# A change to a kernel

A Trainium2 kernel in raw Bass. Each change is traced through the code before it is run; then its result is given, and at the end why.

## The inputs

From the reference program:

~~~python
D_MODEL = 1024
BATCH = 1
SEQ = 512
DEPTH = 1
D_RNN = 1024
RNN_BLOCKS = 16
RNN_BLOCK_DIM = D_RNN // RNN_BLOCKS
CONV_WIDTH = 4
LRU_C = 8.0
N_HEADS = 16
HEAD_DIM = 64
N_KV_GROUPS = 4
HEADS_PER_GROUP = N_HEADS // N_KV_GROUPS
Q_DIM = N_HEADS * HEAD_DIM
KV_DIM = N_KV_GROUPS * HEAD_DIM
CMP_BLOCK = 32
CMP_STRIDE = 16
CMP_HIDDEN = 256
SEL_BLOCK = 64
SEL_TOPN = 16
WINDOW = 512
Q_BLOCK = 128
SEL_Q_CHUNK = 32
ROPE_THETA = 10000.0
FORCE_BONUS = 1e4
NEG_INF = -1e30
N_GROUPS = 4
EXPERTS_PER_GROUP = 4
N_EXPERTS = N_GROUPS * EXPERTS_PER_GROUP
TOP_K_IN_GROUP = 2
D_EXPERT = 512
EPS = 1e-6
IN_DIM = 2 * D_RNN + Q_DIM + 6 * KV_DIM + 3 * N_HEADS + 2 * D_MODEL
kernel_name = "hybrid_rglru_nsa_hiermoe"
~~~

The reference program's inputs, by name, type and shape:

~~~text
x: float32 [1, 512, 1024]
norm1_g: float32 [1, 1024]
w_in: float32 [1, 1024, 6704]
conv_w: float32 [1, 4, 1024]
conv_b: float32 [1, 1024]
lru_wa: float32 [1, 16, 64, 64]
lru_ba: float32 [1, 1024]
lru_wi: float32 [1, 16, 64, 64]
lru_bi: float32 [1, 1024]
lru_lambda: float32 [1, 1024]
w_rnn_out: float32 [1, 1024, 1024]
cmpk_pos: float32 [1, 32, 64]
cmpk_w1: float32 [1, 2048, 256]
cmpk_b1: float32 [1, 256]
cmpk_w2: float32 [1, 256, 64]
cmpk_b2: float32 [1, 64]
cmpv_pos: float32 [1, 32, 64]
cmpv_w1: float32 [1, 2048, 256]
cmpv_b1: float32 [1, 256]
cmpv_w2: float32 [1, 256, 64]
cmpv_b2: float32 [1, 64]
w_nsa_out: float32 [1, 1024, 1024]
w_mix_out: float32 [1, 1024, 1024]
norm2_g: float32 [1, 1024]
router_group_w: float32 [1, 1024, 4]
router_group_b: float32 [1, 4]
router_expert_w: float32 [1, 4, 1024, 4]
router_expert_b: float32 [1, 4, 4]
expert_w_gate: float32 [1, 16, 1024, 512]
expert_w_up: float32 [1, 16, 1024, 512]
expert_w_down: float32 [1, 16, 512, 1024]
final_norm_g: float32 [1024]
~~~

## The kernel

This version passes the check below. Parts that the changes do not touch are left out, as marked.

~~~python
from contextlib import ExitStack
import concourse.bass as bass
from concourse import mybir
F32 = mybir.dt.float32
F32R = mybir.dt.float32r
BF16 = mybir.dt.bfloat16
I32 = mybir.dt.int32
U32 = mybir.dt.uint32
ALU = mybir.AluOpType
ACT = mybir.ActivationFunctionType
AX_X = mybir.AxisListType.X
P = 128
SEQ = 512
D = 1024
KC = D // P
NT = SEQ // P
NF = D // P
HEADS = 16
GROUPS = 4
HPG = HEADS // GROUPS
HD = 64
KVD = GROUPS * HD
CONV = 4
CMP_BLOCK, CMP_STRIDE, CMP_HIDDEN = 32, 16, 256
NCMP = (SEQ - CMP_BLOCK) // CMP_STRIDE + 1
NG, EPG = 4, 4
NE = NG * EPG
DE = 512
EPS = 1e-6
# ... lines 30 to 35 left out
C_KC, C_VC, C_KS, C_VS, C_KW, C_VW = (3072 + KVD * j for j in range(6))
C_NG = C_VW + KVD
C_MG = C_NG + 3 * HEADS
K_ID, K_ROT, K_IOTA = 0, P, 2 * P
# ... lines 40 to 48 left out
V_G1, V_CONVW, V_CONVB, V_BA, V_BI, V_LAM = 0, 8, 40, 48, 56, 64
V_KB1, V_VB1, V_KB2, V_POSK, V_POSV, V_END = 72, 74, 76, 77, 93, 109
RAW = 2
SLOTS = 6
SLOT = 2048
XW = SEQ + CONV - 1
# ... lines 55 to 61 stand in the diff
def attention_steps():
    steps = [("cs", 0), ("s", 0), ("ct", 0)]
    for u in range(UNITS):
# ... lines 65 to 72 left out
def psum_plan():
    uses = []
    def take(name, bank=None):
        uses.append((name, len(uses) % 8 if bank is None else bank))
# ... lines 77 to 87 left out
    for f in range(NF):
        take(("gr", f))
        if f == 1:
            for j in range(NF):
                take(("ra", j))
                take(("ri", j))
# ... lines 94 to 107 stand in the diff
        take(name)
    for f in range(NF):
        take(("ya", f))
# ... lines 111 to 141 left out
    for name, bank in uses:
# ... lines 143 to 145 left out
def build_layer(nc, const, const_b, x, norm1_g, w_in, conv_w, conv_b, lru_wa, lru_ba, lru_wi, lru_bi,
# ... lines 147 to 151 left out
    order = weight_stream()
    slot_no = {name: n for n, name in enumerate(order)}
    h2_dram = nc.dram_tensor("h2_rows", (SEQ, D), F32, kind="Internal").ap()
    ye_dram = nc.dram_tensor("choice_rows", (2 * SEQ + 2, D), F32, kind="Internal").ap()
    with ExitStack() as ctx:
        def sb(name, shape, dt=F32):
            return ctx.enter_context(nc.sbuf_tensor(name, shape, dt))
        def sem(name):
            return ctx.enter_context(nc.semaphore(name))
# ... lines 161 to 170 left out
        reg_c, reg_c_r = region("region_c", 8216 + 4096)
        reg_d, reg_d_r = region("region_d", 4096)
# ... lines 173 to 175 left out
        values = sb("values", [P, 2, NT, KVD])
        consts = sb("consts", [P, K_END])
        consts_b = sb("consts_b", [P, B_END], BF16)
        ones_b = sb("ones_b", [P, P], BF16)
# ... lines 180 to 186 stand in the diff
        ones_row = sb("ones_row", [1, NCMP])
        routerw = sb("router_w", [P, KC, NG + NE])
        rbias = sb("router_bias", [P, NG + NE])
        chosen_b = sb("choice_onehots", [P, 2 * NT * 3 * NE], BF16)
        onehot_b = sb("expert_onehot", [P, NT, NE], BF16)
        slot_tok = sb("slot_token", [P, PASSES * NE + 2], U32)
# ... lines 193 to 197 left out
        def tiles(region, lo, n, width=SEQ):
            return region[:, lo:lo + n * width].rearrange("p (f t) -> p f t", f=n)
        ring = ring_flat[:].rearrange("p (s n) -> p s n", s=SLOTS)
        w_split = ring_r[:, RAW * SLOT:].rearrange("p (b h n) -> p b h n", b=2, h=2)
        w_plain = ring_flat[:, RAW * SLOT:].rearrange("p (b h n) -> p b h n", b=2, h=2)
        hT = (tiles(reg_h_r, 0, KC), tiles(reg_k_r, 0, KC))
# ... lines 204 to 209 left out
        junk = reg_c[:, 4120:4120 + D]
        gh = tiles(reg_g, 0, NF)
        gh_split = (tiles(reg_h_r, 0, NF), tiles(reg_g_r, 0, NF))
        lru_w = tiles(reg_q, 0, 2 * NF, P)
        q = tiles(reg_q, 0, NF)
        keys = reg_k[:].rearrange("p (b g t) -> p b g t", b=2, g=GROUPS)
# ... lines 216 to 222 stand in the diff
        kcmp = tiles(reg_d, 2560, GROUPS, NCMP)
        kcmp_t = reg_d[:, 2688:2688 + 124]
        vcmp = tiles(reg_d, 2816, GROUPS, HD)
        cprobsT = tiles(reg_g, 0, GROUPS)
# ... lines 227 to 229 left out
        x2 = tiles(reg_k, 0, NT, D)
# ... lines 231 to 240 left out
        gf_row = reg_g[:, 0:D]
        ident = consts[:, K_ID:K_ID + P]
        rot = consts[:, K_ROT:K_ROT + P]
        cos = consts[:, K_COS:K_COS + SEQ]
        sin = consts[:, K_SIN:K_SIN + SEQ]
        ident_b = consts_b[:, B_ID:B_ID + P]
        causal_b = consts_b[:, B_CAUSAL:B_CAUSAL + P]
        upper_b = consts_b[:, B_UPPER:B_UPPER + P]
# ... lines 249 to 260 stand in the diff
        att_fac = small[:, 96:104].rearrange("p (b h) -> p b h", b=2)
        cmax = small[:, 104:120].rearrange("p (b h) -> p b h", b=2)
        csum = small[:, 120:136].rearrange("p (b h) -> p b h", b=2)
        comb = small[:, 136:144].rearrange("p (i k) -> p i k", i=NT)
        rank_r = small[:, 144:152].rearrange("p (i k) -> p i k", i=NT)
        ssq2, rstd2, ssq3, rstd3 = (small[:, 160 + 4 * j:164 + 4 * j] for j in range(4))
# ... lines 267 to 296 left out
        iota4 = consts[:, K_IOTAE:K_IOTAE + 4][:, None, :].to_broadcast([P, NT, 4])
        row_parts = consts[:, K_ROWS:K_END].rearrange("p (k v i) -> p k v i", k=2, v=2)
        iota_slot = consts[:, K_IOTA:K_IOTA + P]
        w_ready = [sem(f"w_ready{s}") for s in range(SLOTS)]
        psum_full = [sem(f"psum_full{b}") for b in range(8)]
        psum_free = [sem(f"psum_free{b}") for b in range(8)]
# ... lines 303 to 308 stand in the diff
        x_ready = [sem(f"x_ready{i}") for i in range(NT)]
        const_ready = sem("const_ready")
        masks_ready = sem("masks_ready")
        masks_done = sem("masks_done")
        vec_ready = sem("vec_ready")
        lru_w_zero = sem("lru_w_zero")
        lru_w_ready = sem("lru_w_ready")
        small_w_ready = sem("small_w_ready")
# ... lines 317 to 342 left out
        row_ready = sem("row_ready")
# ... lines 344 to 373 left out
        tok_ready = [sem(f"tok_ready{b}") for b in range(4)]
        tok_used = sem("tok_used")
        sq3_done = sem("sq3_done")
# ... lines 377 to 382 stand in the diff
        def full(eng, *use):
            b, k = plan[use]
            eng.wait_ge(psum_full[b], k)
        def freed(eng, *use):
            b, k = plan[use]
            eng.wait_ge(psum_free[b], k)
        def claim(eng, *use):
            b, k = plan[use]
            if k > 1:
                eng.wait_ge(psum_free[b], k - 1)
        def bank(*use):
            return psum[:, plan[use][0], :]
        def free_of(*use):
            return psum_free[plan[use][0]]
        def full_of(*use):
            return psum_full[plan[use][0]]
        def loads(ring_slot, n):
            return sum(2 if order[k][0] == "v" else 1 for k in range(ring_slot, n, RAW))
        def loaded(eng, n):
            eng.wait_ge(w_ready[n % RAW], loads(n % RAW, n + 1) * 16)
        last_read = {}
        for n in range(4):
            for kind in ("xr", "gr", "q", "ya", "yb"):
                last_read[(kind, n)] = (kind, 2 * n + 1)
        last_read[("mo", 1)], last_read[("mo", 3)] = ("mo", 0, NT - 1), ("mo", 1, NT - 1)
# ... lines 408 to 413 stand in the diff
            last_read[("w1" + kind, 1)] = ("hid" + kind, 1)
        half_read = [("v", 0), ("w1k", 0), ("w1v", 0), ("mo", 0), ("mo", 2)]
        def piece_read(eng, n):
            kind, j = order[n]
            if (kind, j) in half_read:
                eng.wait_ge(first_half_read, half_read.index((kind, j)) + 1)
            else:
                full(eng, *last_read[order[n]])
        def split_weights(eng, n):
# ... lines 423 to 430 stand in the diff
                    eng.activation(w_plain[:, n % 2, 0, half], raw[:, half], ACT.Copy).then_inc(split_hi, 1)
                else:
                    eng.tensor_copy(w_plain[:, n % 2, 0, half], raw[:, half]).then_inc(split_lo, 1)
            elif scalar:
                eng.activation(hi, raw, ACT.Copy).then_inc(split_hi, 1)
            else:
                eng.wait_ge(split_hi, n + 1)
                eng.tensor_tensor(lo, raw, hi.bitcast(F32), ALU.subtract).then_inc(split_lo, 1)
        def cols(src, c0, width):
            return src[0][:, c0:c0 + width].rearrange("(k p) n -> p k n", p=P)
        expert_src = [(expert_w_gate, 0), (expert_w_gate, 1), (expert_w_up, 0), (expert_w_up, 1),
                      (expert_w_down, 0), (expert_w_down, 1)]
        def expert_piece(e, j):
            w, half = expert_src[j]
            kc, n = (4, DE) if j < 4 else (2, D)
            src = w[0].rearrange("e (a k p) n -> (e a) p k n", a=2, p=P)
            dst = ring[:, j, :].rearrange("p (k n) -> p k n", k=kc)
            return dst[:, None], src[bass.ds(e * 2 + half, 1)].rearrange("e p k n -> p e k n")
        def arrived(eng, t, m):
            fills = loads(m, len(order)) if m < RAW else 0
            eng.wait_ge(w_ready[m], (t + (1 if m < 4 else 0) + fills) * 16)
        def used(eng, t, m, last=False):
            eng.wait_ge(piece_used[m % 3], t * 2 + (1 if m < 3 or last else 2))
        def take_high(act, t, m, last=False):
# ... lines 455 to 462 left out
            act.activation(expert_w[:, m % 3, 0, :], ring[:, m, :], ACT.Copy).then_inc(expert_hi, 1)
        def low(m, part):
            hi, lo = expert_w[:, m % 3, 0, part], expert_w[:, m % 3, 1, part]
            return lo, ring[:, m, part], hi.bitcast(F32), ALU.subtract
        def high_taken(eng, t, m, last=False):
            eng.wait_ge(expert_hi, t * 6 + (m - 3 if last else m + 1))
        @block.sync
# ... lines 470 to 496 stand in the diff
                    sp.dma_start(w2v[:], cmpv_w2[0].rearrange("(k p) n -> p k n", p=P)).then_inc(small_w_ready, 16)
                    sp.dma_start(vb2row[:], cmpv_b2).then_inc(small_w_ready, 16)
                    sp.dma_start(routerw[:, :, 0:NG], router_group_w[0].rearrange("(k p) n -> p k n", p=P))\
                        .then_inc(small_w_ready, 16)
                    for g in range(NG):
                        sp.dma_start(routerw[:, :, NG + g * EPG:NG + (g + 1) * EPG],
                                      router_expert_w[0, g].rearrange("(k p) n -> p k n", p=P)).then_inc(small_w_ready, 16)
                    sp.dma_start(rbias[:, 0:NG], router_group_b.to_broadcast([P, NG])).then_inc(small_w_ready, 16)
                    sp.dma_start(rbias[:, NG:], router_expert_b.rearrange("a g e -> a (g e)").to_broadcast([P, NE]))\
                        .then_inc(small_w_ready, 16)
                if n >= RAW:
# ... lines 508 to 514 stand in the diff
                elif kind == "mo":
                    dst = ring[:, n % RAW, :].rearrange("p (k n) -> p k n", k=4)
                    rows = slice(512 * (j % 2), 512 * (j % 2) + 512)
                    src = w_mix_out[0][rows, 512 * (j // 2):512 * (j // 2) + 512].rearrange("(k p) n -> p k n", p=P)
                elif kind == "v":
                    dst = ring[:, n % RAW, :].rearrange("p (k b n) -> p k b n", k=4, b=2)
                    for b, c in enumerate((C_VS, C_VW)):
                        src = w_in[0][512 * j:512 * j + 512, c:c + KVD].rearrange("(k p) n -> p k n", p=P)
                        sp.dma_start(dst[:, :, b, :], src).then_inc(w_ready[n % RAW], 16)
                    continue
                else:
                    w1 = cmpk_w1 if kind == "w1k" else cmpv_w1
                    src = w1[0][1024 * j:1024 * j + 1024, :].rearrange("(k p) n -> p k n", p=P)
                sp.dma_start(dst, src).then_inc(w_ready[n % RAW], 16)
            sp.wait_ge(split_hi, len(order))
            sp.wait_ge(split_lo, len(order))
            for j in range(SLOTS):
                if j >= RAW:
                    piece_read(sp, len(order) - 2 + (j - RAW) // 2)
                dst, src = expert_piece(0, j)
                sp.dma_start(dst, src).then_inc(w_ready[j], 16)
            def load(e, j, t):
                sp.wait_ge(expert_lo, t * 6 + (j + 1))
                sp.sem_inc(passed_wait, 1)
                if j >= 4:
                    sp.wait_ge(expert_lo_pool, t * 2 + (j - 3))
                    sp.sem_inc(passed_wait, 1)
                dst, src = expert_piece(e, j)
                sp.dma_start(dst, src).then_inc(w_ready[j], 16)
            for j in range(4):
                load(1, j, 0)
            sp.wait_ge(route_done, 1)
            pairs = sp.value_load(last_pair[0:1, 0:1], min_val=PAIRS - 1, max_val=PASSES * PAIRS - 1)
            with sp.Fori(1, pairs * 2 + 1) as t:
                for j in range(4):
                    load((t + 1) & (NE - 1), j, t)
                for j in (4, 5):
                    load(t & (NE - 1), j, t)
# ... lines 553 to 559 stand in the diff
        def _(pool):
            count = [0]
            def step(ins):
# ... lines 563 to 567 left out
            pool.memset(xr[:, :, 0:CONV - 1], 0.0).then_inc(pool_const, 1)
# ... lines 569 to 576 left out
            for f in range(NF):
# ... lines 578 to 581 left out
                pool.tensor_tensor(q[:, f, :], q[:, f, :], tmp[:, f % 2, :], ALU.add).then_inc(rope_done, 1)
            for b, kind in enumerate(("ks", "kw")):
                for j in range(2):
                    n = NF + 2 * b + j
                    t, raw = tmp[:, n % 2, :], raw_keys[:, b, j, :]
                    freed(pool, kind, j)
                    full(pool, kind + "rot", j)
                    step(pool.tensor_tensor(raw, raw, cos, ALU.mult))
                    freed(pool, kind + "rot", j)
                    full(pool, "kw", 1)
# ... lines 592 to 598 stand in the diff
                i = u // 8
                n = (i + 1) * P
                pool.wait_ge(fac_done, u + 1)
                pool.tensor_tensor(probs[:, u % 2, :, 0:n], probs[:, u % 2, :, 0:n],
                                   att_fac[:, u % 2, :, None].to_broadcast([P, HPG, n]),
# ... lines 604 to 634 left out
            def lows(t, last=False):
                for m in (4, 5):
                    high_taken(pool, t, m, last)
                    pool.sem_inc(passed_wait, 1)
                    pool.tensor_tensor(*low(m, slice(SLOT // 2, SLOT))).then_inc(expert_lo_pool, 1)
# ... lines 640 to 660 left out
                scatter(n * 2 + 1, n, 1)
            gather(pairs * 2 + 1, pairs, 1)
            lows(pairs * 2 + 1)
# ... lines 664 to 673 stand in the diff
            def step(ins):
                count[0] += 1
                ins.then_inc(act_step, 1)
# ... lines 677 to 692 left out
            act.activation(lt[1], lt[0], ACT.Exp, scale=-1.0).then_inc(lam_exp, 1)
            for f in range(NF):
                full(act, "xr", f)
                act.activation(xr[:, f, CONV - 1:], bank("xr", f), ACT.Copy).then_inc(free_of("xr", f), 1)
                if f % 2:
                    split_weights(act, f // 2 + 2)
            for f in range(NF):
                full(act, "gr", f)
                act.activation(gh[:, f, :], bank("gr", f), ACT.Gelu_apprx_tanh).then_inc(free_of("gr", f), 1)
# ... lines 702 to 706 left out
                for j in range(NF):
                    full(act, "ra", j)
                    act.activation(ga[:, j, :], bank("ra", j), ACT.Sigmoid, bias=vcol[:, V_BA + j:V_BA + j + 1])\
                        .then_inc(free_of("ra", j), 1)
                    full(act, "ri", j)
                    act.activation(gi[:, j, :], bank("ri", j), ACT.Sigmoid, bias=vcol[:, V_BI + j:V_BI + j + 1])\
                        .then_inc(free_of("ri", j), 1)
                    freed(act, "ra", j)
                    act.activation(ga[:, j, :], ga[:, j, :], ACT.Tanh, scale=lru_c[:, j:j + 1]).then_inc(tanh_done, 1)
            for f in range(NF):
                full(act, "q", f)
                act.activation(q[:, f, :], bank("q", f), ACT.Copy).then_inc(free_of("q", f), 1)
                if f % 2:
                    split_weights(act, f // 2 + 10)
                if f != 3:
                    continue
                for j in range(NF):
                    act.wait_ge(lru_a_done, j + 1)
# ... lines 725 to 757 stand in the diff
                    full(act, kind, j)
                    act.activation(raw_keys[:, b, j, :], bank(kind, j), ACT.Copy).then_inc(free_of(kind, j), 1)
                split_weights(act, slot_no[("ya", b)])
            full(act, "kcmp")
            act.activation(kcmp_t, bank("kcmp")[:, 0:124], ACT.Identity, bias=vcol[:, V_KB2:V_KB2 + 1])\
                .then_inc(free_of("kcmp"), 1)
            for f in range(NF):
                act.wait_ge(lru_done, f + 1)
                act.activation(gh_split[0][:, f, :], gh[:, f, :], ACT.Copy).then_inc(act_hi, 1)
# ... lines 767 to 775 left out
            def first_transposes(u):
                for kb in range(min(u // 8 + 1, 2)):
                    full(act, "t", u, kb)
                    act.activation(probsT[:, kb, :], bank("t", u, kb), ACT.Copy).then_inc(free_of("t", u, kb), 1)
            for kind, u in attention_steps():
# ... lines 781 to 785 left out
                elif kind == "s":
# ... lines 787 to 792 left out
                    for h in range(HPG):
                        full(act, "s", u, h)
                        act.activation(probs[:, u % 2, h, 0:n], bank("s", u, h)[:, 0:n], ACT.Exp, scale=SCALE,
                                       bias=att_neg[:, u % 2, h:h + 1], accum_out=att_sum[:, u % 2, h:h + 1])\
                            .then_inc(free_of("s", u, h), 1)
                elif kind == "pv":
# ... lines 799 to 801 left out
                    if u % 2:
# ... lines 803 to 805 left out
                        ps = bank("o", o)[0:HD, :].rearrange("p (c h t) -> p c h t", c=2, h=2)
                        act.activation(oT[0:HD, 2 * g:2 * g + 2, i * P:(i + 1) * P], ps[:, :, 0, :], ACT.Copy)
                        act.activation(oT[HD:P, 2 * g:2 * g + 2, i * P:(i + 1) * P], ps[:, :, 1, :], ACT.Copy)\
                            .then_inc(free_of("o", o), 1)
            full(act, "o", UNITS // 2 - 1)
            for f in range(NF):
                if f % 2 == 0:
                    freed(act, "o", UNITS // 2 - 4 + f // 2)
                act.activation(oT_split[0][:, f, :], oT[:, f, :], ACT.Copy).then_inc(act_hi, 1)
            full(act, "s", UNITS - 1, HPG - 1)
            act.dma_start(x2, x[0].rearrange("(i p) n -> p i n", p=P)).then_inc(x2_ready, 16)
            act.dma_start(g_row, norm2_g.to_broadcast([P, D])).then_inc(row_ready, 16)
            for n in range(2):
                split_weights(act, slot_no[("yb", 2)] + n)
            for f in range(NF):
                act.wait_ge(mix_done, f + 1)
                act.activation(mix_split[0][:, f, :], mg[:, f, :], ACT.Copy).then_inc(act_hi, 1)
# ... lines 823 to 835 left out
            for k in range(1, KC, 2):
                full(act, "h2T", k)
                act.activation(h2T[:, k, :], bank("h2T", k), ACT.Copy).then_inc(free_of("h2T", k), 1)
# ... lines 839 to 851 left out
            def rows_out(e, q, b, last=False):
                used(act, e + 1, 5, last)
                act.wait_ge(y_stored[b], q * 16 + 16)
                act.activation(y_sb[:, b, 0:512], psum[:, 5, :], ACT.Copy).then_inc(y_a, 1)
# ... lines 856 to 893 left out
            for n in range(2 * NT):
# ... lines 895 to 897 left out
                act.dma_start(y_tok[:, n % 4, :], ye_dram[k * SEQ + i * P:k * SEQ + (i + 1) * P, :])\
                    .then_inc(tok_ready[n % 4], 16)
            act.dma_start(gf_row, final_norm_g[None, :].to_broadcast([P, D])).then_inc(row_ready, 16)
            for i in range(NT):
# ... lines 902 to 907 stand in the diff
        def _(dve):
            count = [0]
            def step(ins):
# ... lines 911 to 922 left out
            dve.tensor_copy(vcol[:, 0:V_END], bank("vec")[:, 0:V_END]).then_inc(free_of("vec"), 1)
            freed(dve, "vec")
            split_weights(dve, 0)
            for k in range(KC):
                dve.wait_ge(hT_hi_done, k + 1)
                dve.scalar_tensor_tensor(hT[1][:, k, :], bank("hT", k), vcol[:, V_G1 + k:V_G1 + k + 1],
                                         hT[0][:, k, :].bitcast(F32), ALU.mult, ALU.subtract)\
                    .then_inc(free_of("hT", k), 1)
# ... lines 931 to 944 left out
            dve.tensor_tensor(lru_c, lt[4], lt[1], ALU.add).then_inc(lru_c_done, 1)
# ... lines 946 to 977 left out
            def rotated(n):
# ... lines 979 to 982 left out
                dve.tensor_tensor(tmp[:, n % 2, :], bank(kind + "rot", f), sin, ALU.mult)\
                    .then_inc(free_of(kind + "rot", f), 1)
# ... lines 985 to 1001 left out
            split_weights(dve, 14)
            split_weights(dve, 15)
            for i in range(NT):
# ... lines 1005 to 1020 stand in the diff
                rotated(NF + 2 * b + 1)
            for f in range(NF):
                dve.wait_ge(act_hi, f + 1)
# ... lines 1024 to 1027 left out
            dve.tensor_copy(vcmp[0:NCMP], bank("vcmp")[0:NCMP, 0:KVD].rearrange("p (g d) -> p g d", g=GROUPS))\
                .then_inc(free_of("vcmp"), 1)
# ... lines 1030 to 1037 left out
            dve.tensor_tensor(kcmp, kc_t, tmp[:, 0, 0:124].rearrange("p (g n) -> p g n", g=GROUPS), ALU.add)\
                .then_inc(free_of("kcmprot"), 1)
            for f in range(NF):
                full(dve, "ya", f)
                freed(dve, "mg", f)
# ... lines 1043 to 1049 stand in the diff
                for b in range(2):
                    full(dve, "cs", i, b)
                    ps = bank("cs", i, b)[:, 0:8 * NCMP].rearrange("p (h n) -> p h n", h=8)
                    if i >= 2:
                        full(dve, "ct", GROUPS * (i - 1) - 1)
                    step(dve.tensor_reduce(cmax[:, b, :], ps, AX_X, ALU.max))
                    dve.tensor_tensor(cp[:, b], ps, cmax[:, b, :, None].to_broadcast([P, 8, NCMP]),
                                      ALU.subtract).then_inc(free_of("cs", i, b), 1)
# ... lines 1058 to 1066 left out
            for kind, u in attention_steps():
# ... lines 1068 to 1071 left out
                elif kind == "s":
                    if u:
# ... lines 1074 to 1077 left out
                        c0 = (1 + v % 2) * HEADS + (v // 2) % GROUPS * HPG
# ... lines 1079 to 1085 left out
                elif kind == "ct":
# ... lines 1087 to 1089 left out
                    dve.tensor_copy(cprobsT[0:NCMP, u % GROUPS, :], bank("ct", u)[0:NCMP, :])\
                        .then_inc(free_of("ct", u), 1)
                else:
                    if u == UNITS - 1:
# ... lines 1094 to 1096 left out
                        c0 = (1 + u % 2) * HEADS + (u // 2) % GROUPS * HPG
                        dve.tensor_tensor(att_fac[:, u % 2, :], att_fac[:, u % 2, :], ng[:, u // 8, c0:c0 + HPG],
                                          ALU.mult).then_inc(fac_done, 1)
                    for kb in range(2, u // 8 + 1):
                        full(dve, "t", u, kb)
                        dve.tensor_copy(probsT[:, kb, :], bank("t", u, kb)).then_inc(free_of("t", u, kb), 1)
# ... lines 1103 to 1112 left out
            for f in range(NF):
                full(dve, "yb", f)
                step(dve.tensor_tensor(mg[:, NF + f, :], mg[:, NF + f, :], bank("yb", f), ALU.mult))
                dve.sem_inc(free_of("yb", f), 1)
                dve.tensor_tensor(mg[:, f, :], mg[:, f, :], mg[:, NF + f, :], ALU.add).then_inc(mix_done, 1)
# ... lines 1118 to 1123 left out
            dve.wait_ge(row_ready, 16)
            split_weights(dve, slot_no[("mo", 2)])
            split_weights(dve, slot_no[("mo", 3)])
            def residual(half, i):
                full(dve, "mo", half, i)
                o = x2[:, i, 512 * half:512 * half + 512]
                dve.tensor_tensor(o, o, bank("mo", half, i), ALU.add).then_inc(free_of("mo", half, i), 1)
# ... lines 1131 to 1215 left out
            def take_low(t, m, last=False):
                high_taken(dve, t, m, last)
                dve.tensor_tensor(*low(m, slice(0, SLOT if m < 4 else SLOT // 2))).then_inc(expert_lo, 1)
# ... lines 1219 to 1222 left out
            def rows_out(e, q, b, last=False):
                used(dve, e + 1, 5, last)
                dve.wait_ge(y_stored[b], q * 16 + 16)
                dve.tensor_copy(y_sb[:, b, 512:D], psum[:, 6, :]).then_inc(y_d, 1)
# ... lines 1227 to 1253 left out
                expert_step(n * 2 + 1, n, 0)
                expert_step(n * 2 + 2, n, 1)
            expert_step(pairs * 2 + 1, pairs, 0, last=True)
# ... lines 1257 to 1262 stand in the diff
                    dve.wait_ge(tok_ready[n % 4], 16 * (n // 4 + 1))
# ... lines 1264 to 1275 stand in the diff
        @block.tensor
        def _(pe):
            pe.wait_ge(const_ready, 16)
            pe.wait_ge(vec_ready, 16 * 12)
            pe.transpose(bank("vec")[:, 0:V_END], vrow[0:V_END, :], ident[0:V_END, 0:V_END])\
                .then_inc(full_of("vec"), 1)
            for k in range(KC):
                claim(pe, "hT", k)
            for i in range(NT):
                pe.wait_ge(h_done, i + 1)
                for k in range(KC):
                    ins = pe.transpose(bank("hT", k)[:, i * P:(i + 1) * P], h_sb[:, i, k * P:(k + 1) * P], ident)
                    if i == NT - 1:
                        ins.then_inc(full_of("hT", k), 1)
            for k in range(KC):
                freed(pe, "hT", k)
            def split(n):
                pe.wait_ge(split_hi, n + 1)
                pe.wait_ge(split_lo, n + 1)
                return [w_split[:, n % 2, h, :].rearrange("p (k n) -> p k n", k=KC) for h in range(2)]
            def product(o, lhs, rhs, start, stop):
                pe.matmul(o, lhs[0], rhs[0], start=start, stop=False)
                pe.matmul(o, lhs[0], rhs[1], start=False, stop=False)
                return pe.matmul(o, lhs[1], rhs[0], start=False, stop=stop)
# ... lines 1300 to 1305 stand in the diff
                        pe.wait_ge(act_lo, counted - NF + k + 1)
                    ins = product(bank(kind, f), [v[:, k, (f % 2) * P:(f % 2 + 1) * P] for v in w],
                                  [v[:, k, :] for v in rhs], k == 0, k == KC - 1)
                ins.then_inc(full_of(kind, f), 1)
            def rotation(kind, f):
                freed(pe, kind, f)
                claim(pe, kind + "rot", f)
                raw = q[:, f, :] if kind == "q" else raw_keys[:, int(kind == "kw"), f, :]
                pe.matmul(bank(kind + "rot", f), rot, raw, start=True, stop=True)\
                    .then_inc(full_of(kind + "rot", f), 1)
# ... lines 1316 to 1323 left out
            for f in range(NF):
# ... lines 1325 to 1328 left out
                for j in range(NF):
                    pe.wait_ge(conv_done, j + 1)
                    for m, kind in enumerate(("ra", "ri")):
                        claim(pe, kind, j)
                        pe.matmul(bank(kind, j), lru_w[:, m * NF + j, :], xc[:, j, :], start=True, stop=True)\
                            .then_inc(full_of(kind, j), 1)
            with_rotation("q", NF)
            def half_products(use, n, i, lhs):
# ... lines 1337 to 1343 left out
                if j:
                    ins.then_inc(full_of(*use, i), 1)
                elif i == NT - 1:
                    ins.then_inc(first_half_read, 1)
            def token_products(use, first, lhs):
                for n in (first, first + 1):
                    split(n)
# ... lines 1351 to 1373 stand in the diff
                    n = slot_no[("w1" + kind, h)]
# ... lines 1375 to 1392 stand in the diff
                            ins.then_inc(first_half_read, 1)
            with_rotation("ks", 2)
            with_rotation("kw", 2)
# ... lines 1396 to 1401 stand in the diff
            ins.then_inc(full_of("kcmp"), 1)
            claim(pe, "vcmp")
            for g in range(GROUPS):
                o = bank("vcmp")[0:NCMP, g * HD:(g + 1) * HD]
# ... lines 1406 to 1408 left out
            ins.then_inc(full_of("vcmp"), 1)
            freed(pe, "kcmp")
            claim(pe, "kcmprot")
            pe.matmul(bank("kcmprot")[:, 0:124], rot, kcmp_t, start=True, stop=True).then_inc(full_of("kcmprot"), 1)
            for f in range(NF):
                features("ya", f, gh_split, NF)
            def scores(u):
                i, g, branch = u // 8, (u // 2) % GROUPS, u % 2
                for h in range(HPG):
# ... lines 1418 to 1420 left out
                    pe.matmul(bank("s", u, h)[:, 0:(i + 1) * P], q[half, 2 * g + h // 2, i * P:(i + 1) * P],
                              keys[half, branch, g, 0:(i + 1) * P], start=False, stop=True,
                              skip_group_check=True).then_inc(full_of("s", u, h), 1)
# ... lines 1424 to 1428 left out
            def compressed_scores(i):
                for b in range(2):
# ... lines 1431 to 1437 left out
                    ins.then_inc(full_of("cs", i, b), 1)
            def compressed_transposed(o):
# ... lines 1440 to 1445 left out
                ins.then_inc(full_of("ct", o), 1)
            def weighted_values(u):
# ... lines 1448 to 1454 left out
                for kb in range(i + 2):
                    if kb <= i:
# ... lines 1457 to 1460 left out
                        ins.then_inc(full_of("t", u, kb), 1)
                    if kb:
# ... lines 1463 to 1466 left out
                        if last:
                            ins.then_inc(full_of("o", u // 2), 1)
# ... lines 1469 to 1614 left out
~~~

## The check

Each version is built for the chip and then run in the instruction-level simulator with its race detector on. The run must end, and the outputs must be finite and agree with the reference within bounds. A version can fail by a data race, a semaphore race, a deadlock, NaN or inf, wrong values, a read of memory that it has not written, or a refusal by the build. The simulator fills memory that was never written with NaN and refuses most reads of bytes that still belong to an earlier tile.

## Change 1, to the kernel above

~~~diff
--- before.py
+++ after.py
@@ -55,7 +55,7 @@
 UNITS = NT * GROUPS * 2
 def weight_stream():
     order = [("xr", n) for n in range(4)] + [("gr", n) for n in range(4)] + [("q", n) for n in range(4)]
-    order += [("v", 0), ("v", 1)] + [("mg", n) for n in range(8)]
+    order += [("v", 0), ("v", 1), ("ng", 0)] + [("mg", n) for n in range(8)]
     order += [("kc", 0), ("vc", 0), ("w1k", 0), ("w1k", 1), ("w1v", 0), ("w1v", 1), ("ks", 0), ("kw", 0)]
     order += [("ya", n) for n in range(4)] + [("yb", n) for n in range(4)] + [("mo", n) for n in range(4)]
     return order
@@ -94,14 +94,16 @@
     with_rotation("q", NF)
     for i in range(NT):
         take(("v", i))
-    take(("ng",))
+    take(("ng", 0))
     for f in range(2 * NF):
         take(("mg", f))
+        if f == 7:
+            take(("ngT",))
     for name in (("kc", 0), ("kc", 1), ("vc", 0), ("vc", 1)):
         take(name)
     for kind in ("k", "v"):
-        for name in (("bias" + kind, 0), ("bias" + kind, 1), ("hid" + kind, 0), ("hid" + kind, 1)):
-            take(name)
+        take(("hid" + kind, 0))
+        take(("hid" + kind, 1))
     with_rotation("ks", 2)
     with_rotation("kw", 2)
     for name in (("kcmp",), ("vcmp",), ("kcmprot",)):
@@ -180,7 +182,6 @@
         tmp = sb("tmp", [P, 2, SEQ])
         vcol = sb("vector_columns", [P, P])
         small = sb("small", [P, 192])
-        w_ng = sb("w_branch_gates", [P, KC, 3 * HEADS])
         w2k = sb("cmpk_w2", [P, 2, P])
         w2v = sb("cmpv_w2", [P, 2, HD])
         vb2row = sb("cmpv_b2_row", [1, HD])
@@ -216,7 +217,8 @@
         mg = tiles(reg_c, 0, 2 * NF)
         mix_split = (tiles(reg_d_r, 0, NF), tiles(reg_c_r, 0, NF))
         raw_keys = reg_c[:, 8216:8216 + 4 * SEQ].rearrange("p (b j t) -> p b j t", b=2, j=2)
-        kvc = reg_c[:, 8216:].rearrange("p (b g t) -> p b g t", b=2, g=GROUPS)
+        kv_even = reg_d[:, 0:2048].rearrange("p (b g t) -> p b g t", b=2, g=GROUPS)
+        kv_placed = reg_c[:, 8216:].rearrange("p (b h m j) -> p b h m j", b=2, h=2, j=8)
         probs = reg_c[:, 8216:].rearrange("p (b h t) -> p b h t", b=2, h=HPG)
         probsT = tiles(reg_d, 0, NT)
         hid = reg_d[:, 2048:2048 + 4 * 124].rearrange("p (b c n) -> p b c n", b=2, c=2)
@@ -249,12 +251,12 @@
         cmpmask_b = consts_b[:, B_CMPMASK:B_END].rearrange("p (i n) -> p i n", i=NT)
         vrow = tmp[:, 0, 0:P]
         masks = tmp[:, 1, 0:B_END]
+        ngT = reg_d[0:3 * HEADS, 2048:2048 + SEQ]
         ng = reg_d[:, 3072:3072 + NT * 48].rearrange("p (i c) -> p i c", i=NT)
         ssq, rstd = small[:, 0:4], small[:, 4:8]
         expo = small[:, 8:12]
         lru_c = small[:, 16:24]
         lt = [small[:, 24 + 8 * j:32 + 8 * j] for j in range(5)]
-        posbias = small[:, 64:68]
         att_max = small[:, 72:80].rearrange("p (b h) -> p b h", b=2)
         att_neg = small[:, 80:88].rearrange("p (b h) -> p b h", b=2)
         att_sum = small[:, 88:96].rearrange("p (b h) -> p b h", b=2)
@@ -303,6 +305,7 @@
         split_hi = sem("split_hi")
         split_lo = sem("split_lo")
         first_half_read = sem("first_half_read")
+        placed = sem("placed")
         act_hi = sem("act_hi")
         act_lo = sem("act_lo")
         mix_done = sem("mix_done")
@@ -377,6 +380,8 @@
         var3_done = sem("var3_done")
         rstd3_done = sem("rstd3_done")
         out_done = sem("out_done")
+        out_done_pool = sem("out_done_pool")
+        scaled3 = sem("scaled3")
         stored = sem("stored")
         passed_wait = sem("passed_wait")
         block = ctx.enter_context(nc.Block())
@@ -408,6 +413,7 @@
         last_read[("v", 1)] = ("v", NT - 1)
         for n in range(8):
             last_read[("mg", n)] = ("mg", 2 * n + 1)
+        last_read[("ng", 0)] = ("ng", 0)
         for kind in ("ks", "kw", "kc", "vc"):
             last_read[(kind, 0)] = (kind, 1)
         for kind in ("k", "v"):
@@ -423,8 +429,9 @@
             loaded(eng, n)
             if n >= 2:
                 piece_read(eng, n - 2)
-            raw, scalar = ring[:, n % RAW, :], eng is nc.scalar
-            hi, lo = w_split[:, n % 2, 0, :], w_split[:, n % 2, 1, :]
+            width = slice(0, SLOT // 2 if order[n][0] == "ng" else SLOT)
+            raw, scalar = ring[:, n % RAW, width], eng is nc.scalar
+            hi, lo = w_split[:, n % 2, 0, width], w_split[:, n % 2, 1, width]
             if order[n][0] in ("w1k", "w1v"):
                 half = slice(0, SLOT // 2) if scalar else slice(SLOT // 2, SLOT)
                 if scalar:
@@ -470,27 +477,25 @@
         def _(sp):
             c0 = {"xr": C_XR, "gr": C_GR, "q": C_Q, "ks": C_KS, "kw": C_KW, "mg": C_MG, "kc": C_KC, "vc": C_VC}
             sp.dma_start(consts[:], const).then_inc(const_ready, 16)
+            rows = [(V_G1, norm1_g), (V_CONVB, conv_b), (V_BA, lru_ba), (V_BI, lru_bi), (V_LAM, lru_lambda),
+                    (V_KB1, cmpk_b1), (V_VB1, cmpv_b1)]
+            for r, v in rows:
+                n = v.shape[1] // P
+                sp.dma_start(vrow[r:r + n, :], v[0].rearrange("(a n) -> a n", n=P)).then_inc(vec_ready, 16)
+            sp.dma_start(vrow[V_CONVW:V_CONVW + CONV * NF, :],
+                          conv_w[0].rearrange("w (a n) -> (w a) n", n=P)).then_inc(vec_ready, 16)
+            for r, v in ((V_POSK, cmpk_pos), (V_POSV, cmpv_pos)):
+                sp.dma_start(vrow[r:r + 16, :], v[0].rearrange("(a b) n -> a (b n)", b=2)).then_inc(vec_ready, 16)
+            for h in range(2):
+                sp.dma_start(vrow[V_KB2:V_KB2 + 1, h * HD:(h + 1) * HD], cmpk_b2).then_inc(vec_ready, 16)
             for n, (kind, j) in enumerate(order):
                 if n == RAW:
                     sp.dma_start(masks, const_b).then_inc(masks_ready, 16)
-                    rows = [(V_G1, norm1_g), (V_CONVB, conv_b), (V_BA, lru_ba), (V_BI, lru_bi), (V_LAM, lru_lambda),
-                            (V_KB1, cmpk_b1), (V_VB1, cmpv_b1)]
-                    for r, v in rows:
-                        n = v.shape[1] // P
-                        sp.dma_start(vrow[r:r + n, :], v[0].rearrange("(a n) -> a n", n=P)).then_inc(vec_ready, 16)
-                    sp.dma_start(vrow[V_CONVW:V_CONVW + CONV * NF, :],
-                                  conv_w[0].rearrange("w (a n) -> (w a) n", n=P)).then_inc(vec_ready, 16)
-                    for r, v in ((V_POSK, cmpk_pos), (V_POSV, cmpv_pos)):
-                        sp.dma_start(vrow[r:r + 16, :], v[0].rearrange("(a b) n -> a (b n)", b=2)).then_inc(vec_ready, 16)
-                    for h in range(2):
-                        sp.dma_start(vrow[V_KB2:V_KB2 + 1, h * HD:(h + 1) * HD], cmpk_b2).then_inc(vec_ready, 16)
                     sp.wait_ge(lru_w_zero, 1)
                     for m, w in enumerate((lru_wa, lru_wi)):
                         for h in range(2):
                             sp.dma_start(lru_w[h * HD:(h + 1) * HD, m * NF:(m + 1) * NF, h * HD:(h + 1) * HD],
                                           w[0].rearrange("(f two) i j -> two i f j", two=2)[h]).then_inc(lru_w_ready, 16)
-                    sp.dma_start(w_ng[:], w_in[0][:, C_NG:C_NG + 3 * HEADS].rearrange("(k p) n -> p k n", p=P))\
-                        .then_inc(small_w_ready, 16)
                     for h in range(2):
                         sp.dma_start(w2k[:, :, h * HD:(h + 1) * HD], cmpk_w2[0].rearrange("(k p) n -> p k n", p=P))\
                             .then_inc(small_w_ready, 16)
@@ -508,7 +513,10 @@
                     sp.wait_ge(split_hi, n - RAW + 1)
                     sp.wait_ge(split_lo, n - RAW + 1)
                 dst = ring[:, n % RAW, :].rearrange("p (k n) -> p k n", k=8)
-                if kind in c0:
+                if kind == "ng":
+                    dst = ring[:, n % RAW, 0:SLOT // 2].rearrange("p (k n) -> p k n", k=8)
+                    src = cols(w_in, C_NG, P)
+                elif kind in c0:
                     src = cols(w_in, c0[kind] + 256 * j, 256)
                 elif kind in ("ya", "yb"):
                     src = cols({"ya": w_rnn_out, "yb": w_nsa_out}[kind], 256 * j, 256)
@@ -553,7 +561,10 @@
             for j in (4, 5):
                 load(NE - 1, j, pairs * 2 + 1)
             for i in range(NT):
-                sp.wait_ge(out_done, i + 1)
+                if i < 2:
+                    sp.wait_ge(out_done_pool, i + 1)
+                else:
+                    sp.wait_ge(out_done, i - 1)
                 sp.dma_start(out[0][i * P:(i + 1) * P, :], x2[:, i, :]).then_inc(stored, 16)
             sp.wait_ge(stored, 16 * NT)
         @block.gpsimd
@@ -592,7 +603,7 @@
                     step(pool.tensor_tensor(keys[HD:P, b, 2 * j + 1, :], raw[HD:P], t[HD:P], ALU.add))
                     pool.tensor_tensor(keys[0:HD, b, 2 * j, :], raw[0:HD], t[0:HD], ALU.add).then_inc(rope_done, 1)
             for i in range(1):
-                freed(pool, "ng")
+                freed(pool, "ngT")
                 pool.tensor_scalar(ng[:, i, 0:HEADS], ng[:, i, 0:HEADS], consts[:, K_VALID:K_VALID + 1], None,
                                    ALU.mult).then_inc(ng_done, 1)
             for u in range(UNITS):
@@ -664,10 +675,20 @@
             scatter(pairs * 2, pairs, 0)
             lows(pairs * 2 + 2, last=True)
             scatter(pairs * 2 + 1, pairs, 1)
-            for i in range(NT):
+            def root3(i):
                 pool.wait_ge(var3_done, i + 1)
                 pool.tensor_tensor(rstd3[:, i:i + 1], ssq3[:, i:i + 1], expo[:, 0:1], ALU.pow)\
                     .then_inc(rstd3_done, 1)
+            def gain3(i):
+                pool.wait_ge(scaled3, i + 1)
+                pool.tensor_tensor(x2[:, i, :], x2[:, i, :], gf_row, ALU.mult).then_inc(out_done_pool, 1)
+            pool.wait_ge(row_ready, 32)
+            root3(0)
+            gain3(0)
+            root3(1)
+            root3(2)
+            gain3(1)
+            root3(3)
         @block.scalar
         def _(act):
             count = [0]
@@ -725,33 +746,32 @@
                     act.activation(ga[:, j, :], ga[:, j, :], ACT.Sqrt).then_inc(sqrt_done, 1)
             split_weights(act, 14)
             split_weights(act, 15)
+            split_weights(act, 16)
             act.wait_ge(lru_done, NF)
-            full(act, "ng")
-            act.activation(ng, bank("ng")[:, 0:NT * 48].rearrange("p (i c) -> p i c", i=NT), ACT.Sigmoid)\
-                .then_inc(free_of("ng"), 1)
+            full(act, "ng", 0)
+            act.activation(ngT, bank("ng", 0)[0:3 * HEADS, :], ACT.Sigmoid).then_inc(free_of("ng", 0), 1)
             for f in range(2 * NF):
                 full(act, "mg", f)
                 act.activation(mg[:, f, :], bank("mg", f), ACT.Sigmoid).then_inc(free_of("mg", f), 1)
                 if f % 2:
-                    split_weights(act, f // 2 + 16)
+                    split_weights(act, f // 2 + 17)
             for b, kind in enumerate(("kc", "vc")):
                 for j in range(2):
                     full(act, kind, j)
                     ps = bank(kind, j)
                     for h in range(2):
-                        act.activation(kvc[0:HD, b, 2 * j + h, :], ps[h * HD:(h + 1) * HD, :], ACT.Copy)
-                        ins = act.activation(kvc[HD:P, b, 2 * j + h, 0:SEQ - 1], ps[h * HD:(h + 1) * HD, 1:SEQ],
-                                             ACT.Copy)
+                        act.activation(kv_even[0:HD, b, 2 * j + h, :], ps[h * HD:(h + 1) * HD, 0:SEQ:2], ACT.Copy)
+                        ins = act.activation(kv_even[HD:P, b, 2 * j + h, :], ps[h * HD:(h + 1) * HD, 1:SEQ:2], ACT.Copy)
                     ins.then_inc(free_of(kind, j), 1)
                 split_weights(act, slot_no[("w1k", b)])
             for b, kind in enumerate(("k", "v")):
                 split_weights(act, slot_no[("w1k", 0)] + 2 * b + 2)
                 split_weights(act, slot_no[("w1k", 0)] + 2 * b + 3)
-                freed(act, "bias" + kind, 1)
                 for c in range(2):
                     full(act, "hid" + kind, c)
                     act.activation(hid[:, b, c, :], bank("hid" + kind, c)[:, 0:124], ACT.Gelu_apprx_tanh,
-                                   bias=posbias[:, 2 * b + c:2 * b + c + 1]).then_inc(free_of("hid" + kind, c), 1)
+                                   bias=vcol[:, V_KB1 + 2 * b + c:V_KB1 + 2 * b + c + 1])\
+                        .then_inc(free_of("hid" + kind, c), 1)
             for b, kind in enumerate(("ks", "kw")):
                 for j in range(2):
                     full(act, "hidv", 1)
@@ -902,6 +922,10 @@
                 act.wait_ge(tok_used, 2 * i + 2)
                 if i:
                     act.wait_ge(sq3_done, i)
+                if i >= 2:
+                    act.wait_ge(rstd3_done, i - 1)
+                    act.activation(x2[:, i - 2, :], x2[:, i - 2, :], ACT.Copy, scale=rstd3[:, i - 2:i - 1])\
+                        .then_inc(scaled3, 1)
                 act.activation(reg_d[:, 0:D], x2[:, i, :], ACT.Square, accum_out=ssq3[:, i:i + 1])\
                     .then_inc(sq3_done, 1)
         @block.vector
@@ -1005,16 +1029,24 @@
                 full(dve, "v", i)
                 dve.tensor_copy(values[:, :, i, :], bank("v", i).rearrange("p (b d) -> p b d", b=2))\
                     .then_inc(free_of("v", i), 1)
-            for n in range(slot_no[("mg", 2)], slot_no[("w1v", 0)]):
+            split_weights(dve, 16)
+            for n in range(slot_no[("mg", 2)], slot_no[("mg", 5)]):
                 split_weights(dve, n)
-            for b, kind in enumerate(("k", "v")):
-                split_weights(dve, slot_no[("w1k", 0)] + 2 * b + 2)
-                split_weights(dve, slot_no[("w1k", 0)] + 2 * b + 3)
-                for c in range(2):
-                    full(dve, "bias" + kind, c)
-                    dve.tensor_tensor(posbias[:, 2 * b + c:2 * b + c + 1], bank("bias" + kind, c)[:, 0:1],
-                                      vcol[:, V_KB1 + 2 * b + c:V_KB1 + 2 * b + c + 1], ALU.add)\
-                        .then_inc(free_of("bias" + kind, c), 1)
+            full(dve, "ngT")
+            dve.tensor_copy(ng, bank("ngT")[:, 0:NT * 48].rearrange("p (i c) -> p i c", i=NT))\
+                .then_inc(free_of("ngT"), 1)
+            for n in range(slot_no[("mg", 5)], slot_no[("w1k", 0)]):
+                split_weights(dve, n)
+            for b, kind in enumerate(("kc", "vc")):
+                split_weights(dve, slot_no[("w1k", b)])
+                for j in range(2):
+                    freed(dve, kind, j)
+                for h in range(2):
+                    places = vcol[:, V_POSK + 16 * b + 8 * h:V_POSK + 16 * b + 8 * h + 8]
+                    dve.tensor_tensor(kv_placed[:, b, h], kv_even[:, b].rearrange("p g (m j) -> p (g m) j", j=8),
+                                      places[:, None, :].to_broadcast([P, 128, 8]), ALU.add).then_inc(placed, 1)
+            for n in range(slot_no[("w1v", 0)], slot_no[("ks", 0)] + 2):
+                split_weights(dve, n)
             for b in range(2):
                 rotated(NF + 2 * b)
                 split_weights(dve, slot_no[("ya", b)])
@@ -1043,7 +1075,7 @@
                 dve.tensor_tensor(mg[:, f, :], mg[:, f, :], bank("ya", f), ALU.mult).then_inc(free_of("ya", f), 1)
                 if f % 2:
                     split_weights(dve, slot_no[("ya", 2)] + f // 2)
-            freed(dve, "ng")
+            freed(dve, "ngT")
             dve.wait_ge(ng_done, 1)
             def compressed(i):
                 cp = cprobs[:, i % 2]
@@ -1257,6 +1289,10 @@
             take_low(pairs * 2 + 2, 4, last=True)
             take_low(pairs * 2 + 2, 5, last=True)
             rows_out(pairs * 2 + 1, pairs, 1, last=True)
+            def variance3(i):
+                dve.wait_ge(sq3_done, i + 1)
+                dve.tensor_scalar(ssq3[:, i:i + 1], ssq3[:, i:i + 1], 1.0 / D, EPS, ALU.mult, ALU.add)\
+                    .then_inc(var3_done, 1)
             for i in range(NT):
                 for k in range(2):
                     n = 2 * i + k
@@ -1264,12 +1300,12 @@
                     dve.scalar_tensor_tensor(x2[:, i, :], y_tok[:, n % 4, :], comb[:, i, k:k + 1], x2[:, i, :],
                                              ALU.mult, ALU.add).then_inc(tok_used, 1)
                     dve.wait_ge(tok_used, n + 1)
+                if i:
+                    variance3(i - 1)
             dve.wait_ge(row_ready, 32)
-            for i in range(NT):
-                for j in ((0, 1) if i == 0 else (i + 1,) if i + 1 < NT else ()):
-                    dve.wait_ge(sq3_done, j + 1)
-                    dve.tensor_scalar(ssq3[:, j:j + 1], ssq3[:, j:j + 1], 1.0 / D, EPS, ALU.mult, ALU.add)\
-                        .then_inc(var3_done, 1)
+            for i in range(2, NT):
+                if i == NT - 1:
+                    variance3(i)
                 dve.wait_ge(rstd3_done, i + 1)
                 dve.scalar_tensor_tensor(x2[:, i, :], x2[:, i, :], rstd3[:, i:i + 1], gf_row, ALU.mult, ALU.mult)\
                     .then_inc(out_done, 1)
@@ -1300,6 +1336,8 @@
             def features(kind, f, rhs, counted=0):
                 claim(pe, kind, f)
                 w = split(slot_no[(kind, f // 2)])
+                if kind == "ng":
+                    w = [v.rearrange("p k n -> p (k n)")[:, 0:SLOT // 2].rearrange("p (k n) -> p k n", k=KC) for v in w]
                 for k in range(KC):
                     if counted:
                         pe.wait_ge(act_hi, counted - NF + k + 1)
@@ -1351,23 +1389,21 @@
                     for i in range(NT):
                         half_products(use, n, i, lhs)
             token_products(("v",), slot_no[("v", 0)], hT)
-            pe.wait_ge(small_w_ready, 16 * 12)
-            claim(pe, "ng")
-            for i in range(NT):
-                for k in range(KC):
-                    for h in range(2):
-                        ins = pe.matmul(bank("ng")[:, 48 * i:48 * i + 48], hT[h][:, k, i * P:(i + 1) * P].bitcast(F32),
-                                        w_ng[:, k, :], start=(k == 0 and h == 0), stop=(k == KC - 1 and h == 1))
-            ins.then_inc(full_of("ng"), 1)
+            features("ng", 0, hT)
             for f in range(2 * NF):
                 features("mg", f, hT)
+                if f == 7:
+                    freed(pe, "ng", 0)
+                    claim(pe, "ngT")
+                    for i in range(NT):
+                        ins = pe.transpose(bank("ngT")[:, 48 * i:48 * i + 48], ngT[:, i * P:(i + 1) * P],
+                                           ident[0:3 * HEADS, 0:3 * HEADS])
+                    ins.then_inc(full_of("ngT"), 1)
             for kind in ("kc", "vc"):
                 for f in range(2):
                     features(kind, f, hT)
             for b, kind in enumerate(("k", "v")):
-                for c in range(2):
-                    freed(pe, kind + "c", c)
-                    claim(pe, "bias" + kind, c)
+                pe.wait_ge(placed, 2 * b + 2)
                 for c in range(2):
                     claim(pe, "hid" + kind, c)
                 for h in range(2):
@@ -1375,18 +1411,11 @@
                     pe.wait_ge(split_hi, n + 1)
                     pe.wait_ge(split_lo, n + 1)
                     w1 = w_plain[:, n % 2, 0, :].rearrange("p (k n) -> p k n", k=8)
+                    rhs = kv_placed[:, b, h].rearrange("p (g m) j -> p g m j", g=GROUPS)[:, :, h:h + NCMP, :]
                     for c in range(2):
-                        for j in range(8 * h, 8 * h + 8):
-                            pos = vcol[:, V_POSK + 16 * b + j:V_POSK + 16 * b + j + 1]
-                            ins = pe.matmul(bank("bias" + kind, c)[:, 0:1], w1[:, j % 8, c * P:(c + 1) * P], pos,
-                                            start=(j == 0), stop=(j == 15))
-                        if h:
-                            ins.then_inc(full_of("bias" + kind, c), 1)
-                    for c in range(2):
-                        for j in range(8 * h, 8 * h + 8):
-                            rhs = kvc[:, b, :, 2 * j:2 * j + CMP_STRIDE * (NCMP - 1) + 1:CMP_STRIDE]
-                            ins = pe.matmul(bank("hid" + kind, c)[:, 0:124], w1[:, j % 8, c * P:(c + 1) * P], rhs,
-                                            start=(j == 0), stop=(j == 15))
+                        for j in range(8):
+                            ins = pe.matmul(bank("hid" + kind, c)[:, 0:124], w1[:, j, c * P:(c + 1) * P],
+                                            rhs[:, :, :, j], start=(h == 0 and j == 0), stop=(h == 1 and j == 7))
                         if h:
                             ins.then_inc(full_of("hid" + kind, c), 1)
                         elif c:
@@ -1396,6 +1425,7 @@
             for c in range(2):
                 freed(pe, "hidk", c)
                 freed(pe, "hidv", c)
+            pe.wait_ge(small_w_ready, 16 * 11)
             claim(pe, "kcmp")
             for c in range(2):
                 ins = pe.matmul(bank("kcmp")[:, 0:124], w2k[:, c, :], hid[:, 0, c, :], start=(c == 0), stop=(c == 1))
~~~

### Trace

1. Hunks in order.
- `weight_stream`: `("ng", 0)` is added after `("v", 1)`, so every later piece moves up by one.
- `psum_plan`: `("ng", 0)` and `("ngT",)` are taken; the bias uses go.
- Buffers: `w_ng`, `kvc` and `posbias` go; `kv_even` (`reg_d` 0 to 2048), `kv_placed` (`reg_c` from 8216) and `ngT` (`reg_d` 2048 to 2560, 48 partitions) come.
- Semaphores: `placed`, `out_done_pool` and `scaled3` are new.
- `last_read` gains `ng`; `split_weights` gains `width`.
- Sync: the vector-row loads move ahead of the ring, the `w_ng` load goes, an `ng` ring load comes, and the output waits are divided.
- Pool: `freed(pool, "ngT")`; `root3` and `gain3` at the tail.
- Scalar: gates go to `ngT`, even/odd columns go to `kv_even`, the bias comes from `vcol`, tail scaling is added.
- Vector: piece indices, the `ng` copy, the `placed` adds, `variance3`.
- Tensor: `features("ng", 0, hT)`, four `ngT` transposes, one matmul set per compression half, and the `small_w_ready` wait moves.

2. Stream length by hand: xr 0-3, gr 4-7, q 8-11, v 12-13, ng 14, mg 15-22, kc 23, vc 24, w1k 25-26, w1v 27-28, ks 29, kw 30, ya 31-34, yb 35-38, mo 39-42. The total is 43, where it was 42. The parity of everything after `ng` has flipped, so each use of `n % 2` against a fixed place needs testing.

3. Do the literal indices follow?
- Scalar runs 14, 15, 16, then `f // 2 + 17` for f = 1, 3, .., 15: 17 to 24. Next come `slot_no[("w1k", b)]` = 25 and 26, then 27 to 30.
- Vector runs 14, 15, 16, then 17-19, 20-24, 25, 26, 27-30.

Both engines visit every piece once and in order, so the `split_hi` and `split_lo` counts still mean n + 1.

4. Can the `ngT` section lock? Vector splits 19 before `full(dve, "ngT")`; `piece_read(17)` needs mg 5, which the tensor engine issues before f == 7. The transposes need `freed(pe, "ng", 0)`, which Scalar posts before its mg loop. mg 8 and 9 use piece 19, already split, and mg 10 needs piece 20, split after the copy. Scalar's splits 17 onward wait on their own load and on pieces two earlier. No cycle.

5. Are the `ng` shapes sound? The load is 8 x 128 columns from `C_NG` = 3072 + 1536 = 4608, inside the input matrix. It fills 1024 of 2048 elements; `width` splits those same 1024, and `features` regroups `0:SLOT // 2` with n = 128, so `(f % 2) * P` with f = 0 picks all of it. Rows 0 to 47 are the gates. Each transpose puts [48, 128] into 48 columns, 192 in all, within one bank.

6. Does the compression keep its indexing? `kv_even` column c is token 2c in partitions 0-63 and 2c + 1 above. With c = 8m + j, the token is 16m + 2j. Half h slices m from h to h + 30, so block n reads 16n + 16h + 2j, the old `2 * (8h + j)` at stride 16. The position columns are `8 * h + j`. `kv_placed` holds 2*2*128*8 = 4096, exactly the tail. `pe.wait_ge(placed, 2 * b + 2)` is 2 then 4, matching two adds per b, and each add waits `freed(dve, kind, j)`. The bias folded into `vcol` at `V_KB1 + 2 * b + c` gives 72-75. This holds.

7. Does Vector's split 26, placed after the first two adds, stall? `piece_read(24)` waits for vc 1, whose pieces are already split. Piece 27 waits `first_half_read` >= 2, posted by the first w1k half after `placed` reaches 2. Progress is possible.

8. Counts on sync. `vec_ready`: 7 + 1 + 2 + 2 = 12, as awaited. `small_w_ready`: 2 + 1 + 1 + 1 + 4 + 2 = 11, as awaited. Moving the rows out also removes the rebinding of `n` inside the loop; the old last value was 2, equal to RAW, so nothing depended on it.

9. Where does the odd length meet a fixed address? After the stream, sync runs
`piece_read(sp, len(order) - 2 + (j - RAW) // 2)` for j = 2 to 5. Ring slots 2-5 are also `w_split = ring_r[:, RAW * SLOT:]` with b = `n % 2`: b = 0 is slots 2 and 3 (hi and lo), b = 1 is slots 4 and 5.

With 42 pieces, j = 2, 3 waited on piece 40, which is b = 0, and j = 4, 5 on piece 41, b = 1. With 43, j = 2, 3 wait on piece 41, `("mo", 2)`, whose split sits in b = 1, slots 4 and 5. Slots 2 and 3 hold piece 42, `("mo", 3)`.

10. Could another wait cover it? For `("mo", 2)`, `half_read.index` is 4, so the wait is `first_half_read` >= 5. That is posted under `elif i == NT - 1: ins.then_inc(first_half_read, 1)`, at the end of the first half. `token_products` loops `for n in (first, first + 1): split(n)`, so piece 42's matmuls follow that increment; their own completion is `full_of(*use, i)` in the `if j:` arm.

Before j = 2, sync has only passed `split_hi` >= 43 and `split_lo` >= 43. Those say the splits have been written, not that they have been read. The `full` on `("mo", 1, NT - 1)` comes at j = 4, after the DMAs for j = 2 and 3 are issued.

So `sp.dma_start(dst, src)` into ring slot 2, expert 0's third piece, overwrites the high part of `mo` 3, and slot 3 its low part, while the tensor engine may still read them. The inner lines of `half_products` are left out, but `split` names `w_split[:, n % 2, h, :]`. The Trainium skill's architecture page says engines run in parallel and are ordered only through semaphores. No semaphore orders this pair on any schedule.

11. Remaining places, briefly. `arrived` uses `loads(m, len(order))`, which follows the new length. At the tail, Scalar scales row i - 2 after `rstd3_done` i - 1; `root3(0)` needs `variance3(0)`, run after the i = 1 tokens. `gain3(1)` waits `scaled3` 2, posted at i = 3. Vector's i = 2 waits `rstd3_done` 3, after `variance3(2)`. The stores wait `out_done_pool` 1, 2 and `out_done` 1, 2. It ends, and the last write of each row is by Pool or Vector, not both.

12. Weighing: steps 3 to 8 and 11 close. Step 9 leaves a write and reads of the same SBUF bytes with no order between them, present on every schedule; damaged values would only follow from it. The forecast is that the race detector reports the expert load into ring slot 2 or 3 against the matmuls of the last mixing piece.

Verdict before the run: it fails with a data race (chance of passing: 4 in 100).

### Result

The version failed with a data race.

~~~text
RaceCondition: Single-core race (core 0)
WRITE(weight_ring) without proper synchronization with prior op READ(weight_ring_r) which is PE instruction #2767, but this WRITE is only synchronized with PE instructions through #2752. The current op is SDMA packets on HWDGE queue of SP (qSPDynamicHW) engines 0,1,2,3,4,5,6,7,8,9,10,11,12,13,14,15 (#76 on engine 0).
Prior Instruction I-7382 :  PE Matmult out=[dt.float32@psum_set+3584:[[4096, 128], [1, 512]]] in=[dt.float32r@weight_ring_r_set+4096:[[12288, 128], [1, 512]], dt.float32r@region_c_r_set+2176:[[12312, 128], [1, 128]]] start_tensor_calc=False stop_tensor_calc=False tile_size=(128, 128) tile_position=(0, 0) 
Current Instruction I-214 :  SP DMACopy wait:S[first_half_read]>=5 out=[dt.float32@weight_ring_set+4096:[[12288, 128], [512, 4], [1, 512]]] in=[dt.float32@in_expert_w_up_dram_set:[[512, 128], [65536, 4], [1, 512]]] queue=qSPDynamicHW mode=Copy oob_is_err=True cce_op=AluOpType.bypass single_packet=False ant_dge_precooked=True  update:S[w_ready2]+=16
~~~

## Trying a fix

Steps 9 and 10 found this. The message's wait `first_half_read` >= 5 is for piece 41; its offset 4096 is ring slot 2, the high part of piece 42, still read by PE #2767. The wait must select the piece by buffer parity.

~~~diff
--- before.py
+++ after.py
@@ -539,5 +539,5 @@
             for j in range(SLOTS):
                 if j >= RAW:
-                    piece_read(sp, len(order) - 2 + (j - RAW) // 2)
+                    piece_read(sp, len(order) - 2 + (len(order) + (j - RAW) // 2) % 2)
                 dst, src = expert_piece(0, j)
                 sp.dma_start(dst, src).then_inc(w_ready[j], 16)
~~~

With 43 pieces, slots 2 and 3 now wait for piece 42 through `full` on `("mo", 1, NT - 1)`, and slots 4 and 5 for piece 41. No mixing matmul depends on an expert load, so the earlier `full` wait should not lock. No count or space changes. The remaining risk is a fault in the expert phase or the rewritten tail that this race hid; the printed tail waits close when traced, so a pass is likely. Chance of passing: 88 in 100.

The patched version passed the check.

The pass confirms that the patched wait orders expert 0's loads into slots 2 to 5 after the reads of piece 42, and that the version now ends with values within bounds; it was not run on a chip. The patch cures the fault. It gives up a possible overlap: slots 4 and 5 hold piece 41, read earlier, yet sync issues their loads after waiting for piece 42. The printed lines show no other place to mend.

## Why change 1 failed

The rule is that a load into a buffer must wait for the last read of the piece held there. `split` places piece n by `n % 2`, while the old line in sync counted back from `len(order)`, so the two agreed only for an even length. The 42 pieces before the change protected it: pieces 40 and 41 lay in b = 0 and b = 1.

A chip could be harmed too (not run): the architecture page calls unsynced concurrent access to the same memory a real hazard.

The trace in hindsight. The forecast of a data race was right, and steps 9 and 10 decided it. Step 3's "visits every piece once and in order" rests partly on left-out lines, and step 10 left the inner lines of `half_products` open; the message settles that doubt for slot 2. Slot 3, which step 10 also names, is not in the message; its overlap is likely by the same wait. The failing run stopped at the race, so it left the values of steps 5 and 6 and the tail of step 11 open. The patched version passed, which bears out that nothing there locks, races or spoils the values in this check.

To carry over. When a change adds pieces to, or removes them from, a stream whose buffers alternate by index parity, recompute which buffer each final piece occupies, and check every later wait that picks pieces by `len(order)` against the buffer about to be overwritten.
